# A change to a kernel

A Trainium2 kernel in raw Bass. Each change is traced through the code before it is run; then its result is given, and at the end why.

## The inputs

From the reference program:

~~~python
D_MODEL = 1024
BATCH = 1
SEQ = 256
DEPTH = 1
MIX_WIDTH = D_MODEL
HEAD_DIM = 64
ATTN_WIDTH = MIX_WIDTH // 2
GMLP_WIDTH = MIX_WIDTH - ATTN_WIDTH
N_ATTN_HEADS = ATTN_WIDTH // HEAD_DIM
N_GMLP_HEADS = GMLP_WIDTH // HEAD_DIM
GMLP_HEAD_DIM = GMLP_WIDTH // N_GMLP_HEADS
IN_PROJ_WIDTH = 3 * ATTN_WIDTH + 2 * GMLP_WIDTH
MOBA_BLOCK = 256
MOBA_TOPK = 3
Q_CHUNK = 32
GMLP_CHUNK = 128
D_FF = 2816
ROPE_THETA = 10000.0
NORM_EPS = 1e-6
N_MOD = 9
NEG_INF = -1e30
_first_inputs = first_inputs
_narrow_inputs = first_inputs
DEPTH_2 = 2
GRID_W = 64
CTX_LEN = 256
RMS_EPS = 1e-6
GN_EPS = 1e-6
NA_HEADS = 8
NA_HEAD_DIM = 64
NA_WIDTH = NA_HEADS * NA_HEAD_DIM
WIN_R = 8
WIN_C = 16
HY_WIDTH = D_MODEL - NA_WIDTH
HY_BANDS = 8
HY_EMB = 1 + 2 * HY_BANDS
HY_ORDER = 64
HY_TARGET = 1e-2
HY_FAST_PCT = 0.3
HY_SLOW_PCT = 1.5
EVEN_IN = 3 * NA_WIDTH + 3 * HY_WIDTH
EVEN_CAT = NA_WIDTH + HY_WIDTH
RET_HEADS = 4
RET_KEY_DIM = D_MODEL // RET_HEADS
RET_VAL_DIM = 2 * RET_KEY_DIM
def setup_inputs(seed=0):
    out = dict(first_inputs(seed))
    for name, value in second_inputs(seed + 1).items():
        if name != "x":
            out[name + "_2"] = value
    return out
def setup_inputs(seed=0):
    import zlib
    import numpy as np
    out = dict(_drawn_inputs(seed))
    spreads = {}
    factors = {'gmlp_ln_g': 3.032,
     'gmlp_ln_b': 2.913,
     'ctx_2': 24.954,
     'c_ctx_2': 15.047,
     'b_mod_2': 8.0,
     'norm_gain_2': 8.0,
     'na_q_gain_2': 64.0,
     'na_k_gain_2': 64.0,
     'na_rpb_2': 64.0,
     'hy_conv_b_2': 8.0,
     'hy_fw1_2': 8.0,
     'hy_fb1_2': 8.0,
     'hy_fw2_2': 7.957,
     'hy_fb2_2': 8.0,
     'hy_fw3_2': 7.97,
     'hy_fb3_2': 8.0,
     'hy_fw4_2': 7.992,
     'hy_freq_2': 8.0,
     'ret_logit_f_2': 43.832,
     'ret_logit_b_2': 43.352,
     'ret_in_2': 6.721,
     'ret_out_2': 6.771}
    for name, (base, spread) in spreads.items():
        noise = np.random.default_rng([zlib.crc32(name.encode()), seed]).standard_normal(out[name].shape)
        drawn = base * np.exp(spread * noise) if base else spread * noise
        out[name] = jnp.asarray(drawn.astype(out[name].dtype))
    for name, factor in factors.items():
        out[name] = (out[name] * factor).astype(out[name].dtype)
    return out
~~~

## The kernel

This version passes the check below. Parts that the changes do not touch are left out, as marked.

~~~python
from contextlib import ExitStack
import numpy as np
import concourse.bass as bass
from concourse import mybir
P = 128
D = 1024
SEQ = 256
N_FF = 2816
KD = D // P
KF = N_FF // P
EPS = 1e-6
F32 = mybir.dt.float32
# ... lines 13 to 16 left out
BLK = 2048
DBLK = 11 * P
CREDIT = 2
HEADS = 8
NEG = -1e30
ROUND = 12582912.0
VEC = {}
# ... lines 24 to 28 left out
    VEC[_n] = _at
# ... lines 30 to 42 left out
BASE, INFO = {}, {}
# ... lines 44 to 46 left out
    INFO[_n] = (_m, _b, _t)
    _at += _b
# ... lines 49 to 56 stand in the diff
ADA_BASE = {}
_at = ADA_FIRST
# ... lines 59 to 62 left out
NORMS = {}
# ... lines 64 to 66 left out
    NORMS[_n] = (_r, _c, _k)
# ... lines 68 to 99 left out
def y_before(name):
    r, base, _ = NORMS[name]
# ... lines 102 to 104 left out
SUMMED_NORMS = list(SUMMED.values())
# ... lines 106 to 116 left out
def two_blocks(nc, x_t, ctx_t, vec, w_t, w_d, w_ada, emb_t, fw1, fw23, fw4, window, dft, rope1, sgu_w, sgu_b,
               causal, na_bias, rope2, dist, consts, out_t):
    at = [nc.sbuf_usable_end - nc.sbuf_bytes_remaining]
    at[0] = (at[0] + 63) // 64 * 64
    end = nc.sbuf_usable_end
    def sb(name, shape, dt=F32):
        size = int(np.prod(shape[1:])) * 4
        t = nc.alloc_sbuf_tensor_at(name, shape, dt, offset=at[0])
        at[0] += (size + 31) // 32 * 32
        assert at[0] <= end, (name, at[0], end)
        return t
    X = sb("X", [P, KD, 512])
    small = sb("small", [P, 64])
    cact = sb("cact", [P, 32])
    at[0] += 128
    y_at = at[0]
    Yh = sb("Yh", [P, 4096], F32R)
    YhB = nc.alloc_sbuf_tensor_at("YhB", [P, 4096], F32R, offset=y_at - 64)
    V = sb("V", [P, NVEC])
    MOD = sb("MOD", [P, 216, 2])
    at[0] += 192
    yl_at = at[0]
    Yl = sb("Yl", [P, 4096], F32R)
    YlB = nc.alloc_sbuf_tensor_at("YlB", [P, 4096], F32R, offset=yl_at - 64)
    raw = sb("raw", [P, 2, BLK])
    whi = sb("whi", [P, 2, BLK], F32R)
    wlo = sb("wlo", [P, 2, BLK], F32R)
    ada = sb("ada", [P, 2, KD * P])
    ones = sb("ones", [P, P])
    ident = sb("ident", [P, P])
    TMP = sb("TMP", [P, 2, 512])
    SUM = TMP[:, 0, :]
    SQ = sb("SQ", [P, 2, 512])
    RS = sb("RS", [P, 512])
    at[0] = (at[0] + 64 - 128 + 255) // 256 * 256 + 128
    region = at[0]
# ... lines 153 to 162 left out
    FA = sb("FA", [64, 256]); FK = sb("FK", [64, 256]); FS = sb("FS", [64, 3, 256])
    WIN = sb("WIN", [P, 2, 512]); HN = sb("HN", [P, 2, 1024]); CS = sb("CS", [P, 1024])
    HF = nc.alloc_sbuf_tensor_at("HF", [P, 8, 512], F32, offset=y_at - 64)[:, :, 256:512]
    DF0 = nc.alloc_sbuf_tensor_at("DF0", [P, 8, 512], F32, offset=yl_at - 64)[:, 2:6, 256:512]
# ... lines 167 to 180 stand in the diff
    SW = sb("SW", [P, 8, P]); SBI = sb("SBI", [P, 4, P]); MG = sb("MG", [P, 8, 256]); VG = sb("VG", [P, 2, 512])
    ROT = sb("ROT", [P, 2, 256])
    S1 = sb("S1", [P, 2, 384]); P1 = sb("P1", [P, 2, 384]); PT1 = sb("PT1", [P, 2, 384])
    keys_of = (slice(0, 128), slice(128, 384))
# ... lines 185 to 193 left out
    at[0] = region - 64
# ... lines 195 to 208 left out
    def out_lo(kt):
        at = 512 * (kt // 4) + 256
# ... lines 211 to 217 left out
    Yh8, Yl8, YhB8, YlB8 = rhs_t(Yh), rhs_t(Yl), rhs_t(YhB), rhs_t(YlB)
    def row_view(name):
        return (YhB8, YlB8) if name in SHORT_ROWS else (Yh8, Yl8)
    def inner_of(name):
        return (HhB, HlB) if INFO[name][2] == 256 else (Hh, Hl)
    def vcol(name, i=0, rows=P):
        return V[0:rows, VEC[name] + i:VEC[name] + i + 1]
    def mod(which, n, chunk, stream):
        return MOD[:, 72 * which + 8 * n + chunk, stream:stream + 1]
# ... lines 227 to 232 left out
    sem = Sems()
    with ExitStack() as ctx:
        pg = [ps("pg0", [P, 2, 512]), ps("pg1", [P, 2, 512])]
        px = [ps(f"px{i}", [P, 2, 512]) for i in range(2)]
# ... lines 237 to 249 left out
        def norm_bank(name):
            return px[0] if name == "b1_0" else pg[0]
        def spectrum_bank(g):
            return (pg[0][:, 1, :], px[0][:, 0, :], px[0][:, 1, :], pg[1][:, 1, :])[g]
        def root_bank(name):
            return px[0][:, 1, :] if name == "b1_0" else pg[1][:, 0, :]
# ... lines 256 to 266 left out
        def _(sp):
            def unit(step, n):
                sp.wait_ge(sem["ada_used"], step + (n - 2 + CREDIT + 1))
                sp.dma_start(ada[:, n % 2, :], w_ada[bass.ds(step + n, 1), :, :].rearrange("a p n -> (a p) n"))\
# ... lines 271 to 278 stand in the diff
                for b, (kind, x) in enumerate(B1_IN):
                    n = base + b
                    sp.wait_ge(sem["lo_ready"], n - 2 + CREDIT + 1)
                    sp.dma_start(raw[:, n % 2, :], w_t[first + B1_AT[kind] + x, :, :]).then_inc(sem[f"raw{n % 2}_in"], 16)
# ... lines 283 to 295 left out
                    sp.wait_ge(sem["lo_ready"], n - 2 + CREDIT + 1)
                    sp.dma_start(raw[:, n % 2, :], w_t[first + L0_AT[kind] + x, :, :]).then_inc(sem[f"raw{n % 2}_in"], 16)
                    if b == 1:
                        sp.wait_ge(sem["pe_block"], CREDIT + base)
                        sp.dma_start(BD[:], consts[:, 2, :]).then_inc(sem["mix_in"], 16)
                    if b == 3:
                        sp.wait_ge(sem["ada_used"], ADA_BASE["l0_in"] + CREDIT)
# ... lines 303 to 310 left out
                    sp.wait_ge(sem["lo_ready"], n - 2 + CREDIT + 1)
                    sp.dma_start(raw[:, n % 2, :], w_t[first + b, :, :]).then_inc(sem[f"raw{n % 2}_in"], 16)
                    if b == 1:
                        sp.wait_ge(sem["pe_block"], CREDIT + base)
# ... lines 315 to 317 left out
                        sp.wait_ge(sem["ada_used"], 216 + CREDIT)
                        sp.dma_start(DIST, dist).then_inc(sem["dist_in"], 16)
            def load(name):
# ... lines 321 to 329 left out
                mode, blocks, _ = INFO[name]
# ... lines 331 to 335 left out
                def weights(j, u):
                    sp.wait_ge(sem["lo_ready"], j * 2 + (base + u - 2 + CREDIT + 1))
                    sp.dma_start(raw[:, u % 2, 0:size], src[bass.ds(j * 2 + (first + u), 1), :, :].rearrange("a p n -> (a p) n"))\
                        .then_inc(sem[f"raw{u % 2}_in"], 16)
                def units(j, u):
                    for k in range(rate):
                        unit(j * 2 * rate, ADA_BASE[name] + u * rate + k)
                if not rate:
# ... lines 344 to 349 stand in the diff
                    with sp.Fori(0, blocks // 2 - 1) as j:
                        weights(j, 1)
                        units(j, 0)
                        weights(j, 2)
# ... lines 354 to 368 left out
        def _(pool):
            pool.memset(ones[:], 1.0).then_inc(sem["ones_ready"], 1)
            pool.sem_inc(sem["square_used"], CREDIT)
# ... lines 372 to 375 left out
                pool.wait_ge(sem["square_ready"], base + 1)
# ... lines 377 to 379 left out
                    pool.wait_ge(sem["square_ready"], base + c + 1)
                    pool.wait_ge(sem["square_used"], base + c + CREDIT)
                    pool.tensor_tensor(SUM[:, 0:tokens], SUM[:, 0:tokens], SQ[:, c % 2, 0:tokens], ALU.add)\
                        .then_inc(sem["square_used"], 1)
# ... lines 384 to 387 left out
                pool.wait_ge(sem["hi_ready"], n + 1)
                pool.wait_ge(sem["lo_ready"], n + CREDIT)
# ... lines 390 to 392 left out
                ins.then_inc(sem["lo_ready"], 1)
# ... lines 394 to 412 left out
            def ctx_squares(k):
                c = (k + 1) // 2
                if k == 0:
                    pool.wait_ge(sem["ctx_in"], 16)
                    ins = pool.tensor_tensor(ctx_sum, X[:, 0, 256:512], X[:, 0, 256:512], ALU.mult)
                else:
                    pool.wait_ge(sem["ctx_pool"], k)
                    if k % 2:
                        ins = pool.tensor_tensor(ctx_square, X[:, c, 256:512], X[:, c, 256:512], ALU.mult)
                    else:
                        ins = pool.tensor_tensor(ctx_sum, ctx_sum, ctx_square, ALU.add)
                ins.then_inc(sem["ctx_pool"], 1)
# ... lines 425 to 435 stand in the diff
                                   HN[:, :, 512:1024].rearrange("p a (b n) -> p a b n", n=256), op).then_inc(sem["pool_unit"], 1)
            hidden_lo("b1_gu1")
# ... lines 438 to 449 stand in the diff
            pool.affine_select(out=SW[:, :, :], in_=SW[:, :, :], pattern=[[0, HEADS], [1, P]], compare_op=ALU.is_ge, fill=0.0,
                               base=0, channel_multiplier=-1).then_inc(sem["sgu_w_ready"], 1)
            for n in range(BASE["b1_in"] + 3, BASE["b1_in"] + 12):
                block_lo(n)
# ... lines 454 to 468 left out
            pool.wait_ge(sem["pe_block"], CREDIT + base)
            bias_load(0)
            bias_load(1)
            pool.wait_ge(sem["lo_ready"], base + 2 + CREDIT)
# ... lines 473 to 502 left out
        def _(act):
# ... lines 504 to 518 left out
            def hi_static(n, size):
                act.wait_ge(sem[f"raw{n % 2}_in"], (n // 2 + 1) * 16)
                act.wait_ge(sem["pe_block"], n - 2 + CREDIT + 1)
                act.activation(whi[:, n % 2, 0:size], raw[:, n % 2, 0:size], ACT.Copy).then_inc(sem["hi_ready"], 1)
            def hi_loop(n, step, size):
                act.wait_ge(sem[f"raw{n % 2}_in"], step * 8 + (n // 2 + 1) * 16)
                act.wait_ge(sem["pe_block"], step + (n - 2 + CREDIT + 1))
                act.activation(whi[:, n % 2, 0:size], raw[:, n % 2, 0:size], ACT.Copy).then_inc(sem["hi_ready"], 1)
            def nothing(j, u):
                pass
            def gate_evac(name):
                tokens = INFO[name][2]
                ev = EVAC[name][1]
                def evac(j, u):
                    act.wait_ge(sem["pe_block"], j * 2 + (BASE[name] + u + CREDIT + 1))
                    act.wait_ge(sem["dve_evac"], j * 2 + (ev + u - 1))
                    act.activation(SQ[:, u, 0:tokens], pg[u][:, 0, 0:tokens], ACT.Silu).then_inc(sem["gate_ready"], 1)
                    act.wait_ge(sem["dve_evac"], j * 2 + (ev + u + 1))
                    act.activation(inner_of(name)[0][:, bass.ds(j * 2 + u, 1), 0:tokens], TMP[:, u:u + 1, 0:tokens], ACT.Copy)\
                        .then_inc(sem["h_hi"], 1)
# ... lines 539 to 545 stand in the diff
                if name == "b1_1":
                    keep_spectrum(0)
                    keep_spectrum(1)
                act.wait_ge(sem["square_used"], base + k + CREDIT)
# ... lines 550 to 560 stand in the diff
                    act.wait_ge(sem["scaled"], base + c + 1)
                    for s, cols in streams(tokens):
                        ins = act.activation(row_view(name)[0][:, c + post, cols], TMP[:, c % 2, cols], ACT.Identity, bias=shift(c, s)) \
                            if shift else act.activation(row_view(name)[0][:, c + post, cols], TMP[:, c % 2, cols], ACT.Copy)
                    ins.then_inc(sem["y_hi"], 1)
# ... lines 566 to 572 left out
                act.wait_ge(sem["square_used"], base + 6 + CREDIT)
# ... lines 574 to 581 left out
                        act.activation(SQ[:, 1, 256:512], X[:, 7, 256:512], ACT.Square).then_inc(sem["square_ready"], 1)
                    if c == 5:
                        act.wait_ge(sem["square_used"], base + k + CREDIT)
                        act.activation(small[:, 18:20], px[1][:, 1, 0:2], ACT.Sqrt, bias=small[:, 0:1], scale=1.0 / D)\
                            .then_inc(sem["rms_ready"], 1)
# ... lines 587 to 589 left out
                            act.wait_ge(sem["pe_block"], n - 2 + CREDIT + 1)
                        part = slice(512 * (c - 4), 512 * (c - 3))
                        ins = act.activation(whi[:, n % 2, part], raw[:, n % 2, part], ACT.Copy)
                ins.then_inc(sem["hi_ready"], 1)
            def rest_hi(name, shift, chunks):
                for c in chunks:
                    act.wait_ge(sem["scaled"], NORMS[name][1] + c + 1)
                    act.activation(row_view(name)[0][:, c, 256:512], TMP[:, c % 2, 256:512], ACT.Identity, bias=shift(c, 1)).then_inc(sem["y_hi"], 1)
            def squares(name):
                mode, _, tokens = INFO[name]
                _, base, _ = NORMS[SUMMED[name]]
                done = EVAC[name][1]
                def evac(j, u):
# ... lines 603 to 611 left out
                        act.wait_ge(sem["square_used"], m + (base + CREDIT))
                        act.activation(SQ[:, :, 0:tokens], X[:, bass.ds(m, 2), 0:tokens], ACT.Square).then_inc(sem["square_ready"], 2)
# ... lines 614 to 617 left out
                    act.wait_ge(sem["square_used"], m + (base - 1 + CREDIT))
                    ins = act.activation(SQ[:, v:v + 1, 0:tokens], X[:, bass.ds(m, 1), 0:tokens], ACT.Square)
                    if name == "b1_down2":
# ... lines 621 to 661 stand in the diff
                    .then_inc(sem["filter_done"], 1)
            def ctx_hi(evac):
# ... lines 664 to 678 left out
            def merged_norm():
                r, base, _ = NORMS["final"]
                second("l0_gu1")
                act.wait_ge(sem["square_used"], base + 8 + CREDIT)
                act.activation(small[:, 16:18], pg[1][:, 0, 0:2], ACT.Sqrt, bias=small[:, 0:1], scale=1.0 / D).then_inc(sem["rms_ready"], 1)
                act.wait_ge(sem["rms_inverse"], wide.index("final") + 1)
                act.activation(small[:, 18:20], small[:, 22:24], ACT.Sqrt, bias=small[:, 0:1], scale=1.0 / D).then_inc(sem["rms_ready"], 1)
                for c in range(8):
                    act.wait_ge(sem["scaled"], base + c + 1)
                    act.activation(Yh8[:, c, 0:256], TMP[:, c % 2, 0:256], ACT.Identity, bias=mod(1, 0, c, 0)).then_inc(sem["y_hi"], 1)
            def ffn(blockname, i, tokens):
                which = ("b1", "l0", "l1").index(blockname)
                if blockname + str(i) == "l00":
                    merged_norm()
# ... lines 693 to 702 stand in the diff
                ahead(name, 4, ctx_hi(after) if name == "b1_down2" else after, True)
            ffn("b1", 0, 256)
            norm("b1_1", lambda c: X[:, c, 0:256], 256, lambda c, s: mod(0, 3, c, s), 0, "b1_in")
# ... lines 706 to 709 left out
                act.activation(whi[:, n % 2, :], raw[:, n % 2, :], ACT.Copy).then_inc(sem["hi_ready"], 1)
# ... lines 711 to 721 left out
            def att_exp(h):
# ... lines 723 to 725 left out
                for qt in range(2):
                    at = 4 + 2 * (h % 2) + qt
# ... lines 728 to 741 left out
                    act.activation(SQ4[:, h // 2, :], MG[:, h // 2, :], ACT.Square).then_inc(sem["square_ready"], 1)
# ... lines 743 to 779 left out
                act.activation(TMP4[:, c, :], MG[:, 4 + c, :], ACT.Square).then_inc(sem["square_ready"], 1)
            act.preload_act_table(ACT.Sqrt)
            r, base, _ = NORMS["merge"]
            act.wait_ge(sem["square_used"], base + 8 + CREDIT)
            act.activation(small[:, 16:20], pg[1][:, 1, 0:4], ACT.Sqrt, bias=small[:, 0:1], scale=1.0 / 512)\
                .then_inc(sem["rms_ready"], 1)
            b1_next_hi(9)
            for c in range(8):
                act.wait_ge(sem["scaled"], base + c + 1)
# ... lines 789 to 798 left out
                act.activation(whi[:, n % 2, :], raw[:, n % 2, :], ACT.Copy).then_inc(sem["hi_ready"], 1)
# ... lines 800 to 909 left out
                act.wait_ge(sem["pe_block"], n + CREDIT + 1)
# ... lines 911 to 941 left out
        def _(pe):
            pe.sem_inc(sem["pe_block"], CREDIT)
            def three(out, w_hi, w_lo, y_hi, y_lo, first, last):
                pe.matmul(out, w_hi, y_hi, start=first, stop=False)
                pe.matmul(out, w_hi, y_lo, start=False, stop=False)
                return pe.matmul(out, w_lo, y_hi, start=False, stop=last)
            def spread(columns):
                for bank, col in columns:
                    for kt in range(8):
                        m = pe.matmul(px[bank][:, kt // 4, P * (kt % 4):P * (kt % 4) + P],
                                      cact[:, 4 * kt + col:4 * kt + col + 1].broadcast_to([P, P]), ident[:, :],
                                      start=True, stop=True)
                m.then_inc(sem["c_spread"], 1)
# ... lines 955 to 962 left out
                pe.wait_ge(sem["lo_ready"], n + CREDIT + 1)
# ... lines 964 to 966 left out
                last.then_inc(sem["pe_block"], 1)
                pe.wait_ge(sem["lo_ready"], n + CREDIT + 2)
# ... lines 969 to 978 left out
                last.then_inc(sem["pe_block"], 1)
            def lead_total(name):
                r, base, k = NORMS[name]
                pe.wait_ge(sem["square_used"], base + k - 1 + CREDIT)
                units_done = {"l0_1": ADA_BASE["l0_in"], "l1_0": 216}
                if name in units_done:
                    pe.wait_ge(sem["ada_used"], units_done[name] + CREDIT)
# ... lines 986 to 999 left out
                pe.wait_ge(sem["square_ready"], base + k)
                for t in range(2):
                    m = pe.matmul(px[1][:, 1, t:t + 1], SQ[:, 1, 256 + P * t:256 + P * t + P], ones[:, 0:1], start=False, stop=(t == 1))
                m.then_inc(sem["square_used"], 1)
            def rest_turn(name):
                pe.wait_ge(sem["rms_inverse"], wide.index(name) + 1)
                for t in range(2):
                    m = pe.matmul(px[0][:, 1, P * t:P * t + P], small[:, 22 + t:23 + t].broadcast_to([P, P]), ident[:, :], start=True, stop=True)
                m.then_inc(sem["rms_spread"], 1)
# ... lines 1009 to 1021 left out
                    last.then_inc(sem["pe_block"], 1)
# ... lines 1023 to 1027 left out
                pe.wait_ge(sem["lo_ready"], n + CREDIT + 1)
                part = lead_products(name, 0, n, False)
                pe.wait_ge(sem["dve_evac"], ebase)
                pe.wait_ge(sem["lo_ready"], n + CREDIT + 2)
# ... lines 1032 to 1038 left out
                    pe.wait_ge(sem["y_lo"], base + kt + 1)
                    for half in range(2):
                        last = part(kt, half, second)
                last.then_inc(sem["pe_block"], 1)
# ... lines 1043 to 1045 left out
                last.then_inc(sem["pe_block"], 1)
# ... lines 1047 to 1058 left out
                                pe.wait_ge(sem["lo_ready"], j * 4 + (base + 2 * v + half + CREDIT + 1))
# ... lines 1060 to 1124 left out
            def turn_back(name, tokens):
                pe.wait_ge(sem["rms_inverse"], wide.index(name) + 1)
                for t in range(tokens // P):
                    m = pe.matmul(root_bank(name)[:, P * t:P * t + P], small[:, 20 + t:21 + t].broadcast_to([P, P]), ident[:, :],
                                  start=True, stop=True)
                m.then_inc(sem["rms_spread"], 1)
# ... lines 1131 to 1141 left out
            def merged_start():
# ... lines 1143 to 1148 left out
                def total(squares, first):
# ... lines 1150 to 1162 left out
                for col in (22, 20):
                    for t in range(2):
                        at = P * t + (0 if col == 22 else 256)
# ... lines 1166 to 1182 left out
            def ffn(blockname, i, tokens):
# ... lines 1184 to 1188 left out
                if blockname + str(i) == "l10":
                    lead_blocks("l1_0", "l1_gu1")
# ... lines 1191 to 1230 stand in the diff
                for b in range(2):
                    for jt in range(2):
# ... lines 1233 to 1700 left out
        def _(dve):
            count = [0]
            def link(ins):
# ... lines 1704 to 1711 stand in the diff
            def lo_static(n, size):
                dve.wait_ge(sem["hi_ready"], n + 1)
                dve.tensor_tensor(wlo[:, n % 2, 0:size], raw[:, n % 2, 0:size], whi[:, n % 2, 0:size].bitcast(F32), ALU.subtract)\
                    .then_inc(sem["lo_ready"], 1)
            def lo_loop(n, step, size):
                dve.wait_ge(sem["hi_ready"], step + (n + 1))
                dve.tensor_tensor(wlo[:, n % 2, 0:size], raw[:, n % 2, 0:size], whi[:, n % 2, 0:size].bitcast(F32), ALU.subtract)\
                    .then_inc(sem["lo_ready"], 1)
# ... lines 1720 to 1731 stand in the diff
                dve.wait_ge(sem[f"ada{n % 2}_in"], step * 8 + 16 * ((n - ADA_FIRST) // 2 + 1))
                slot = 56 + 4 * (n % 2)
                total, part = small[:, slot:slot + streams], small[:, slot + 2:slot + 3]
# ... lines 1735 to 1749 left out
            def units(name, step, u):
                rate = ADA_RATE.get(name, 0)
                for k in range(rate):
                    unit(step * rate, ADA_BASE[name] + u * rate + k, 1 if ADA_BASE[name] < 72 else 2)
# ... lines 1754 to 1757 left out
            def gain(which, n):
# ... lines 1759 to 1761 left out
                scale = MOD[:, 72 * which + 24 * n + 8:72 * which + 24 * n + 16, 0:ns]
# ... lines 1763 to 1805 left out
            def resid_evac(name, which, n):
                mode, _, tokens = INFO[name]
# ... lines 1808 to 1814 left out
                def evac(j, u):
# ... lines 1816 to 1823 left out
                    else:
                        dve.wait_ge(sem["pe_block"], j * 2 + (base + u + CREDIT + 1))
                        add(j * 4 + 2 * u, u, 0)
                        add(j * 4 + 2 * u + 1, u, 1).then_inc(sem["dve_evac"], 1)
# ... lines 1828 to 1836 stand in the diff
                if yb:
                    dve.wait_ge(sem["y_lo"], yb)
                def lo(c):
                    dve.wait_ge(sem["y_hi"], yb + c + 1)
                    for s, cols in streams(tokens):
                        hi_part = row_view(name)[0][:, c + post, cols].bitcast(F32)
                        if shift:
                            ins = dve.scalar_tensor_tensor(row_view(name)[1][:, c + post, cols], TMP[:, c % 2, cols], shift(c, s), hi_part,
# ... lines 1845 to 1848 left out
                for c in range(k):
                    if c >= 2:
                        dve.wait_ge(sem["y_lo"], yb + c - 1)
                    for s, cols in streams(tokens):
                        ins = dve.scalar_tensor_tensor(TMP[:, c % 2, cols], chunks_of(c)[:, cols], gain(c, s), inverse[:, cols], ALU.mult, ALU.mult)
                    ins.then_inc(sem["scaled"], 1)
# ... lines 1855 to 1862 stand in the diff
                r, base, k = NORMS[name]
                down = LEAD[name]
# ... lines 1865 to 1937 left out
            def merged_norm():
                r, base, _ = NORMS["final"]
# ... lines 1940 to 1963 left out
                for c in range(8):
                    ins = dve.scalar_tensor_tensor(X[:, c, 0:256], X[:, c, 0:256], vcol("norm_final", c), RS[:, 0:256], ALU.mult, ALU.mult)
                link(ins)
                dve.wait_ge(sem["lo_ready"], BASE["l0_gu1"] + 2 + CREDIT)
            def ffn(blockname, i, which, tokens, k):
                if blockname + str(i) == "l00":
                    merged_norm()
                elif blockname + str(i) == "l10":
# ... lines 1972 to 1982 stand in the diff
                half_gate(which, 2 * i)
                name = f"{blockname}_down{i + 1}"
                after = resid_evac(name, which, 6 * i + 2)
                ahead(name, 4, ctx_y(after) if name == "b1_down2" else after, True)
            dve.wait_ge(sem["vec_in"], 16)
            two_pi = 2.0 * np.pi
# ... lines 1989 to 2024 stand in the diff
            def b1_keep_v(i):
                x, tt = B1_IN[i // 2][1], i % 2
# ... lines 2027 to 2039 left out
            def att_maximum(h):
                at = 4 + 2 * (h % 2)
# ... lines 2042 to 2048 left out
            def att_scale(h):
                at = 12 + 2 * (h % 2)
# ... lines 2051 to 2505 left out
~~~

## The check

Each version is built for the chip and then run in the instruction-level simulator with its race detector on. The run must end, and the outputs must be finite and agree with the reference within bounds. A version can fail by a data race, a semaphore race, a deadlock, NaN or inf, wrong values, a read of memory that it has not written, or a refusal by the build. The simulator fills memory that was never written with NaN and refuses most reads of bytes that still belong to an earlier tile.

## Change 1, to the kernel above

~~~diff
--- before.py
+++ after.py
@@ -49,8 +49,8 @@
 NBLOCKS = _at
 ORDER = [p[0] for p in PHASES]
 ADA_FIRST = 16
-POOL_UNITS = (9, 11, 12, 13)
-DVE_UNITS = (0, 1, 2, 3, 4, 5, 6, 7, 8, 10, 14, 15)
+POOL_UNITS = (1, 10, 3, 13, 5, 7)
+DVE_UNITS = (8, 0, 9, 2, 11, 12, 4, 14, 6, 15)
 ADA_RATE = {"b1_gu1": 1, "b1_down1": 1, "b1_gu2": 1, "l0_gu1": 2, "l0_down1": 1,
             "l0_gu2": 2, "l0_down2": 1}
 ADA_MORE = {"b1_in": 18, "l0_down1": 2}
@@ -167,14 +167,9 @@
     taps = nc.alloc_sbuf_tensor_at("HP", [P, 22, 512], F32, offset=region - 64)
     def HP(part):
         return taps[:, 14 + 4 * part:18 + 4 * part, 256:512]
-    at[0] = region + 43776
-    ADA0 = sb("ADA0", [P, 11, KD * P])
-    ADA1 = nc.alloc_sbuf_tensor_at("ADA1", [P, 4, KD * P], F32, offset=y_at)
-    ADA2 = nc.alloc_sbuf_tensor_at("ADA2", [P, KD * P], F32, offset=yl_at)
+    FIRST = sb("FIRST", [P, 15, KD * P])
     def first_unit(n):
-        if n < 11:
-            return ADA0[:, n, :]
-        return ADA1[:, n - 11, :] if n < 15 else ADA2[:, :]
+        return FIRST[:, n, :] if n < 15 else ada[:, 1, :]
     over()
     QK1 = sb("QK1", [P, 8, 256]); VN1 = sb("VN1", [P, 2, 512]); GU = sb("GU", [P, 8, 256])
     ROPE1 = sb("ROPE1", [P, 2, 256]); ROT1 = sb("ROT1", [P, P]); CAU = sb("CAU", [P, 384])
@@ -271,8 +266,14 @@
                     .then_inc(sem[f"ada{n % 2}_in"], 16)
             sp.dma_start(V[:, :], vec).then_inc(sem["vec_in"], 16)
             sp.dma_start(ident[:, :], consts[:, 0, :]).then_inc(sem["const_in"], 16)
-            for n in range(ADA_FIRST):
-                sp.dma_start(first_unit(n), w_ada[n, :, :]).then_inc(sem[f"ada_first{n // 2}"], 16)
+            sp.dma_start(X[:, 0:4, 0:256], x_t[:, 0:4, :]).then_inc(sem["x_in"], 16)
+            sp.dma_start(X[:, 4:8, 0:256], x_t[:, 4:8, :]).then_inc(sem["x_more_in"], 16)
+            for c in range(8):
+                for n in (8 + c, c):
+                    sp.dma_start(first_unit(n), w_ada[n, :, :]).then_inc(sem[f"ada_first{n % 8}"], 16)
+                if c in (3, 4):
+                    u = c - 3
+                    sp.dma_start(raw[:, u, :], w_t[u, :, :]).then_inc(sem[f"raw{u}_in"], 16)
             def load_b1_in():
                 base = BASE["b1_in"]
                 first = sum(INFO[p][1] for p in ORDER[:ORDER.index("b1_in")] if INFO[p][0] != "d")
@@ -344,6 +345,15 @@
                     with sp.Fori(0, blocks // 2) as j:
                         weights(j, 0)
                         weights(j, 1)
+                    return
+                if name == "b1_gu1":
+                    with sp.Fori(0, blocks // 2 - 1) as j:
+                        units(j, 0)
+                        weights(j, 2)
+                        units(j, 1)
+                        weights(j, 3)
+                    units(blocks // 2 - 1, 0)
+                    units(blocks // 2 - 1, 1)
                     return
                 weights(0, 0)
                 if blocks > 2:
@@ -425,11 +435,24 @@
             for k, n in enumerate(POOL_UNITS):
                 if k == 0:
                     pool.wait_ge(sem["c_kept"], 1)
-                pool.wait_ge(sem[f"ada_first{n // 2}"], 32)
+                pool.wait_ge(sem[f"ada_first{n % 8}"], 32)
                 pool.tensor_tensor(first_unit(n), first_unit(n), CS[:, :], ALU.mult).then_inc(sem["pool_unit"], 1)
             pool.dma_start(DF0, dft[:, 0:2].rearrange("p a b n -> p (a b) n")).then_inc(sem["dft_in"], 16)
-            pool.wait_ge(sem["taps_used"], 1)
-            pool.wait_ge(sem["lo_ready"], CREDIT + 2)
+            def block_lo(n):
+                pool.wait_ge(sem["hi_ready"], n + 1)
+                for q in range(4):
+                    part = slice(512 * q, 512 * q + 512)
+                    ins = pool.tensor_tensor(wlo[:, n % 2, part], raw[:, n % 2, part], whi[:, n % 2, part].bitcast(F32), ALU.subtract)
+                ins.then_inc(sem["lo_ready"], 1)
+            pool.wait_ge(sem["lo_ready"], CREDIT + 1)
+            block_lo(1)
+            pool.wait_ge(sem["taps_copied"], 2)
+            pool.wait_ge(sem["filter_more_in"], 32)
+            pool.wait_ge(sem["ada_used"], ADA_FIRST + CREDIT)
+            for tt in range(2):
+                taps_of = HN[:, tt, :].rearrange("p (a n) -> p a n", a=2)
+                pool.tensor_tensor(taps_of, taps_of, WIN[:, tt:tt + 1, :].broadcast_to([P, 2, 512]), ALU.mult).then_inc(sem["taps_weighted"], 1)
+            pool.wait_ge(sem["taps_weighted"], 2)
             for part, op in ((0, ALU.add), (1, ALU.subtract)):
                 pool.tensor_tensor(HP(part).rearrange("p (a b) n -> p a b n", b=2),
                                    HN[:, :, 0:512].rearrange("p a (b n) -> p a b n", n=256),
@@ -438,12 +461,6 @@
             sum_squares("b1_1")
             pool.wait_ge(sem["filter_done"], 4)
             pool.dma_start(spectrum_dram.rearrange("p a b (c n) -> p (a b c) n", n=256), HF).then_inc(sem["spectrum_out"], 16)
-            def block_lo(n):
-                pool.wait_ge(sem["hi_ready"], n + 1)
-                for q in range(4):
-                    part = slice(512 * q, 512 * q + 512)
-                    ins = pool.tensor_tensor(wlo[:, n % 2, part], raw[:, n % 2, part], whi[:, n % 2, part].bitcast(F32), ALU.subtract)
-                ins.then_inc(sem["lo_ready"], 1)
             pool.wait_ge(sem["lo_ready"], BASE["b1_in"] + 2 + CREDIT)
             block_lo(BASE["b1_in"] + 2)
             pool.wait_ge(sem["mix_in"], 96)
@@ -539,7 +556,7 @@
                 return evac
             def norm(name, chunks_of, tokens, shift, post, following=None):
                 r, base, k = NORMS[name]
-                if name not in SUMMED_NORMS and name != "b1_0":
+                if name not in SUMMED_NORMS:
                     for c in range(k):
                         act.wait_ge(sem["square_used"], base + c - 1 + CREDIT)
                         act.activation(SQ[:, c % 2, 0:tokens], chunks_of(c), ACT.Square).then_inc(sem["square_ready"], 1)
@@ -550,11 +567,6 @@
                 n = tokens // P
                 act.activation(small[:, 16:16 + n], norm_bank(name)[:, 0, 0:n], ACT.Sqrt, bias=small[:, 0:1], scale=1.0 / D)\
                     .then_inc(sem["rms_ready"], 1)
-                if name == "b1_0":
-                    unit_sum(2)
-                    hi_static(0, BLK)
-                    unit_sum(3)
-                    hi_static(1, BLK)
                 if following:
                     second(following)
                 for c in range(k):
@@ -621,41 +633,74 @@
                         ins = act.activation(SQ[:, v, 256:512], X[:, m, 0:256], ACT.Square, scale=vcol("norm_final", m))
                     ins.then_inc(sem["square_ready"], 1)
                 return evac
+            act.preload_act_table(ACT.Silu)
             for t, src in ((EMB, emb_t), (FW1, fw1), (FW23, fw23)):
                 act.dma_start(t[:], src).then_inc(sem["filter_in"], 16)
-            act.dma_start(FW4[:], fw4).then_inc(sem["fw4_in"], 16)
-            act.dma_start(X[:, 0:4, 0:256], x_t[:, 0:4, :]).then_inc(sem["x_in"], 16)
-            act.dma_start(X[:, 4:8, 0:256], x_t[:, 4:8, :]).then_inc(sem["x_more_in"], 16)
             act.wait_ge(sem["vec_in"], 16)
             act.activation(cact[:, :], V[:, VEC["c"]:VEC["c"] + 32], ACT.Silu).then_inc(sem["cact_ready"], 1)
-            act.dma_start(WIN[:], window).then_inc(sem["window_in"], 16)
-            act.wait_ge(sem["c_spread"], 1)
-            act.activation(CS[:, :].rearrange("p (a n) -> p a n", a=2), px[1][:, :, :], ACT.Copy).then_inc(sem["c_kept"], 1)
-            def unit_sum(k):
-                n, total = POOL_UNITS[k], small[:, 40 + k:41 + k]
+            act.dma_start(FW4[:], fw4).then_inc(sem["filter_more_in"], 16)
+            act.dma_start(WIN[:], window).then_inc(sem["filter_more_in"], 16)
+            def first_square(c):
+                act.wait_ge(sem["square_used"], c - 1 + CREDIT)
+                act.activation(SQ[:, c % 2, 0:256], X[:, c, 0:256], ACT.Square).then_inc(sem["square_ready"], 1)
+            def first_sine(layer):
+                act.wait_ge(sem["small_ready"], layer + 2)
+                act.activation(FS[:, layer, :], pg[0][0:64, 0, 0:256], ACT.Sin).then_inc(sem["sine_ready"], 1)
+            def unit_sum(n):
+                k = POOL_UNITS.index(n)
+                total = small[:, 40 + k:41 + k]
                 act.wait_ge(sem["pool_unit"], k + 1)
                 act.activation(first_unit(n), first_unit(n), ACT.Copy, accum_out=total).then_inc(sem["unit_done"], 1)
                 act.wait_ge(sem["unit_done"], 2 * k + 1)
-                act.activation(MOD[:, n, 0:1], total, ACT.Identity, bias=V[:, VEC["b_mod"] + n:VEC["b_mod"] + n + 1])\
-                    .then_inc(sem["unit_done"], 1)
-            def first_square(c):
-                act.wait_ge(sem["square_used"], c - 1 + CREDIT)
-                act.activation(SQ[:, c % 2, 0:256], X[:, c, 0:256], ACT.Square).then_inc(sem["square_ready"], 1)
-            for layer in range(3):
-                act.wait_ge(sem["sine_arg"], layer + 1)
-                act.activation(FS[:, layer, :], FA[:, :], ACT.Sin).then_inc(sem["sine_ready"], 1)
-                if layer == 1:
-                    act.wait_ge(sem["x_in"], 16)
-                    for c in range(4):
-                        first_square(c)
+                if n < 8:
+                    ins = act.activation(MOD[:, n, 0:1], total, ACT.Identity, bias=V[:, VEC["b_mod"] + n:VEC["b_mod"] + n + 1])
+                else:
+                    act.wait_ge(sem["small_ready"], 1)
+                    ins = act.activation(MOD[:, n, 0:1], total, ACT.Identity, bias=small[:, 20 + n:21 + n], scale=vcol("norm_ffn1", n - 8))
+                ins.then_inc(sem["unit_done"], 1)
+            def first_hi(c):
+                act.wait_ge(sem["scaled"], c + 1)
+                if c in POOL_UNITS:
+                    act.wait_ge(sem["unit_done"], 2 * POOL_UNITS.index(c) + 2)
+                else:
+                    act.wait_ge(sem["ada_used"], CREDIT + DVE_UNITS.index(c) + 1)
+                act.activation(YhB8[:, c, 0:256], TMP[:, c % 2, 0:256], ACT.Identity, bias=mod(0, 0, c, 0)).then_inc(sem["y_hi"], 1)
+            act.wait_ge(sem["x_in"], 16)
+            first_square(0)
+            first_square(1)
+            act.wait_ge(sem["c_spread"], 1)
+            act.activation(CS[:, :].rearrange("p (a n) -> p a n", a=2), px[1][:, :, :], ACT.Copy).then_inc(sem["c_kept"], 1)
+            first_square(2)
+            first_square(3)
+            first_sine(0)
             act.wait_ge(sem["x_more_in"], 16)
-            first_square(4)
-            first_square(5)
-            unit_sum(0)
+            for c in range(4, 8):
+                first_square(c)
+            act.preload_act_table(ACT.Sqrt)
+            act.wait_ge(sem["square_used"], 8 + CREDIT)
+            act.activation(small[:, 16:18], pg[0][:, 1, 0:2], ACT.Sqrt, bias=small[:, 0:1], scale=1.0 / D).then_inc(sem["rms_ready"], 1)
+            act.preload_act_table(ACT.Silu)
+            first_sine(1)
             unit_sum(1)
-            first_square(6)
-            first_square(7)
-            act.preload_act_table(ACT.Sqrt)
+            unit_sum(10)
+            first_hi(0)
+            first_sine(2)
+            first_hi(1)
+            hi_static(0, BLK)
+            first_hi(2)
+            act.wait_ge(sem["filter_sum"], 4)
+            for tt in range(2):
+                act.activation(HN[:, tt, :].rearrange("p (a n) -> p a n", a=2), pg[tt][:, :, :], ACT.Copy).then_inc(sem["taps_copied"], 1)
+            unit_sum(3)
+            hi_static(1, BLK)
+            first_hi(3)
+            unit_sum(13)
+            first_hi(4)
+            unit_sum(5)
+            first_hi(5)
+            first_hi(6)
+            unit_sum(7)
+            first_hi(7)
             def keep_spectrum(g):
                 act.wait_ge(sem["taps_spectrum"], g + 1)
                 act.activation(HF[:, 2 * g:2 * g + 2, :], spectrum_bank(g).rearrange("p (b n) -> p b n", n=256), ACT.Copy, scale=1.0 / 256)\
@@ -693,10 +738,11 @@
                 elif blockname + str(i) == "l10":
                     lead_norm("l1_0", lambda c, s: mod(2, 0, c, s), "l1_gu1")
                     rest_hi("l1_0", lambda c, s: mod(2, 0, c, s), range(8))
-                else:
+                elif blockname + str(i) != "b10":
                     norm(f"{blockname}_{2 * i}", lambda c: X[:, c, 0:tokens], tokens,
-                         lambda c, s: mod(which, 6 * i, c, s), 0, f"{blockname}_gu{i + 1}" if blockname + str(i) != "b10" else None)
-                act.preload_act_table(ACT.Silu)
+                         lambda c, s: mod(which, 6 * i, c, s), 0, f"{blockname}_gu{i + 1}")
+                if blockname + str(i) != "b10":
+                    act.preload_act_table(ACT.Silu)
                 ahead(f"{blockname}_gu{i + 1}", 2, gate_evac(f"{blockname}_gu{i + 1}"))
                 name = f"{blockname}_down{i + 1}"
                 after = squares(name) if name in SUMMED else nothing
@@ -1191,40 +1237,63 @@
                     product("l1_gu1", 2)
                     product("l1_down1")
                     return
+                if blockname + str(i) == "b10":
+                    product("b1_gu1", 2)
+                    product("b1_down1")
+                    return
                 norm(f"{blockname}_{2 * i}", tokens)
                 if f"{blockname}_gu{i + 1}" in ("b1_gu2", "l0_gu2"):
                     spread([(1, 2), (0, 3)])
                 product(f"{blockname}_gu{i + 1}")
                 product(f"{blockname}_down{i + 1}")
-            pe.wait_ge(sem["cact_ready"], 1)
-            pe.wait_ge(sem["ones_ready"], 1)
-            pe.wait_ge(sem["const_in"], 16)
-            spread([(1, 0)])
             def first_sums(a, b):
                 for c in range(a, b):
                     pe.wait_ge(sem["square_ready"], c + 1)
                     for t in range(2):
-                        m = pe.matmul(norm_bank("b1_0")[:, 0, t:t + 1], SQ[:, c % 2, P * t:P * t + P], ones[:, 0:1],
+                        m = pe.matmul(pg[0][:, 1, t:t + 1], SQ[:, c % 2, P * t:P * t + P], ones[:, 0:1],
                                       start=(c == 0 and t == 0), stop=(c == 7 and t == 1))
                     m.then_inc(sem["square_used"], 1)
-            pe.wait_ge(sem["filter_in"], 48)
-            for layer in range(3):
+            def filter_layer(layer):
                 if layer:
                     pe.wait_ge(sem["sine_ready"], layer)
                 pe.matmul(pg[0][0:64, 0, 0:256], FW1[:, :] if layer == 0 else FW23[:, layer - 1, :],
                           EMB[:, :] if layer == 0 else FS[:, layer - 1, :], start=True, stop=True).then_inc(sem["filter_sum"], 1)
+            def first_block(u, chunks):
+                for kt in chunks:
+                    pe.wait_ge(sem["y_lo"], kt + 1)
+                    for half in range(2):
+                        w = slice(256 * kt + P * half, 256 * kt + P * half + P)
+                        last = three(pg[u][:, half, 0:256], whi[:, u, w], wlo[:, u, w], YhB8[:, kt, 0:256], YlB8[:, kt, 0:256], kt == 0, kt == 7)
+                if kt == 7:
+                    last.then_inc(sem["pe_block"], 1)
+            pe.wait_ge(sem["cact_ready"], 1)
+            pe.wait_ge(sem["const_in"], 16)
+            spread([(1, 0)])
+            pe.wait_ge(sem["ones_ready"], 1)
+            pe.wait_ge(sem["filter_in"], 48)
+            filter_layer(0)
             first_sums(0, 4)
+            filter_layer(1)
+            first_sums(4, 8)
+            turn_back("b1_0", 256)
+            filter_layer(2)
+            pe.wait_ge(sem["rms_ready"], 1)
             pe.wait_ge(sem["sine_ready"], 3)
-            pe.wait_ge(sem["fw4_in"], 16)
+            pe.wait_ge(sem["filter_more_in"], 32)
             for tt in range(2):
                 for half in range(2):
                     m = pe.matmul(pg[tt][:, half, :], FS[:, 2, P * tt:P * tt + P], FW4[:, 512 * half:512 * half + 512],
                                   start=True, stop=True)
             m.then_inc(sem["filter_sum"], 1)
-            first_sums(4, 8)
-            turn_back("b1_0", 256)
-            pe.wait_ge(sem["taps_used"], 1)
-            product("b1_gu1")
+            pe.wait_ge(sem["taps_copied"], 2)
+            pe.wait_ge(sem["lo_ready"], CREDIT + 1)
+            first_block(0, range(0, 4))
+            pe.wait_ge(sem["lo_ready"], CREDIT + 2)
+            first_block(1, range(0, 4))
+            for kt in (4, 5, 6, 7):
+                first_block(0, (kt,))
+                first_block(1, (kt,))
+            product("b1_gu1", 2)
             product("b1_down1")
             def taps_spectrum(g):
                 part, f = g // 2, g % 2
@@ -1704,8 +1773,7 @@
                 count[0] += 1
                 ins.then_inc(sem["dve_chain"], 1)
                 dve.wait_ge(sem["dve_chain"], count[0])
-            dve.memset(small[:, :], EPS).then_inc(sem["eps_ready"], 1)
-            dve.wait_ge(sem["eps_ready"], 1)
+            link(dve.memset(small[:, :], EPS))
             dve.sem_inc(sem["dve_evac"], CREDIT)
             dve.sem_inc(sem["lo_ready"], CREDIT)
             dve.sem_inc(sem["ada_used"], CREDIT)
@@ -1720,12 +1788,15 @@
             def first_units(*numbers):
                 for n in numbers:
                     k = DVE_UNITS.index(n)
-                    dve.wait_ge(sem[f"ada_first{n // 2}"], 32)
+                    dve.wait_ge(sem[f"ada_first{n % 8}"], 32)
                     w, total = first_unit(n).rearrange("p (a n) -> p a n", a=2), small[:, 56 + k % 2:57 + k % 2]
                     dve.tensor_tensor_reduce(w, w, px[1][:, :, :], 1.0, 0.0, ALU.mult, ALU.add, total).then_inc(sem["ada_sum"], 1)
                     dve.wait_ge(sem["ada_sum"], k + 1)
-                    dve.tensor_scalar(MOD[:, n, 0:1], total, V[:, VEC["b_mod"] + n:VEC["b_mod"] + n + 1], None, ALU.add)\
-                        .then_inc(sem["ada_used"], 1)
+                    if n < 8:
+                        ins = dve.tensor_scalar(MOD[:, n, 0:1], total, V[:, VEC["b_mod"] + n:VEC["b_mod"] + n + 1], None, ALU.add)
+                    else:
+                        ins = dve.tensor_scalar(MOD[:, n, 0:1], total, vcol("norm_ffn1", n - 8), small[:, 20 + n:21 + n], ALU.mult, ALU.add)
+                    ins.then_inc(sem["ada_used"], 1)
                     if k >= 1:
                         dve.wait_ge(sem["ada_used"], k + CREDIT)
             def unit(step, n, streams):
@@ -1828,9 +1899,8 @@
                 return evac
             def norm(name, chunks_of, tokens, gain, shift, post, following=None):
                 r, base, k = NORMS[name]
-                if name != "b1_0":
-                    dve.wait_ge(sem["rms_ready"], r + 1)
-                    dve.reciprocal(small[:, 20:20 + tokens // P], small[:, 16:16 + tokens // P]).then_inc(sem["rms_inverse"], 1)
+                dve.wait_ge(sem["rms_ready"], r + 1)
+                dve.reciprocal(small[:, 20:20 + tokens // P], small[:, 16:16 + tokens // P]).then_inc(sem["rms_inverse"], 1)
                 dve.wait_ge(sem["rms_spread"], wide.index(name) + 1)
                 inverse = root_bank(name)
                 yb = y_before(name)
@@ -1855,8 +1925,6 @@
                     if c:
                         lo(c - 1)
                 lo(k - 1)
-                if name == "b1_0":
-                    lo_static(1, BLK)
                 if following:
                     lo_static(BASE[following] + 1, BLK)
             def lead_norm(name, gate, gain, shift, following):
@@ -1972,11 +2040,10 @@
                     gain(2, 0)
                     lead_norm("l1_0", lambda s: mod(1, 8, 7, s), lambda c, s: mod(2, 1, c, s), lambda c, s: mod(2, 0, c, s), "l1_gu1")
                     rest("l1_0", lambda c, s: mod(2, 1, c, s), lambda c, s: mod(2, 0, c, s))
-                else:
+                elif blockname + str(i) != "b10":
                     gain(which, 2 * i)
                     norm(f"{blockname}_{2 * i}", lambda c: X[:, c, 0:tokens], tokens, lambda c, s: mod(which, 6 * i + 1, c, s),
-                         lambda c, s: mod(which, 6 * i, c, s), 0,
-                         f"{blockname}_gu{i + 1}" if blockname + str(i) != "b10" else None)
+                         lambda c, s: mod(which, 6 * i, c, s), 0, f"{blockname}_gu{i + 1}")
                 if f"{blockname}_gu{i + 1}" in ("b1_gu2", "l0_gu2"):
                     dve.wait_ge(sem["c_spread"], 2 if blockname == "b1" else 3)
                 ahead(f"{blockname}_gu{i + 1}", 2, hidden_evac(f"{blockname}_gu{i + 1}", k * KF))
@@ -1989,36 +2056,69 @@
             c1 = 6.28125
             c2 = float(np.round((two_pi - c1) * 2 ** 22) / 2 ** 22)
             c3 = two_pi - c1 - c2
-            for layer in range(3):
+            link(dve.tensor_scalar(small[:, 28:36], V[:, VEC["b_mod"] + 8:VEC["b_mod"] + 16], 1.0, None, ALU.add))
+            dve.tensor_tensor(small[:, 28:36], small[:, 28:36], V[:, VEC["norm_ffn1"]:VEC["norm_ffn1"] + 8], ALU.mult)\
+                .then_inc(sem["small_ready"], 1)
+            def sine_argument(layer):
+                arg = pg[0][0:64, 0, 0:256]
                 dve.wait_ge(sem["filter_sum"], layer + 1)
                 if layer:
                     dve.wait_ge(sem["sine_ready"], layer)
-                link(dve.tensor_scalar(FA[:, :], pg[0][0:64, 0, 0:256], vcol("ffn_vec", layer, 64), vcol("ffn_vec", 3, 64),
-                                       ALU.add, ALU.mult))
-                link(dve.tensor_scalar(FK[:, :], FA[:, :], 1.0 / two_pi, ROUND, ALU.mult, ALU.add))
+                link(dve.tensor_scalar(arg, arg, vcol("ffn_vec", layer, 64), vcol("ffn_vec", 3, 64), ALU.add, ALU.mult))
+                link(dve.tensor_scalar(FK[:, :], arg, 1.0 / two_pi, ROUND, ALU.mult, ALU.add))
                 link(dve.tensor_scalar(FK[:, :], FK[:, :], ROUND, None, ALU.subtract))
                 for part in (c1, c2, c3):
-                    link(dve.scalar_tensor_tensor(FA[:, :], FK[:, :], -part, FA[:, :], ALU.mult, ALU.add))
-                dve.tensor_scalar(FA[:, :], FA[:, :], 3.1415925, -3.1415925, ALU.min, ALU.max).then_inc(sem["sine_arg"], 1)
-                if layer == 0:
-                    dve.wait_ge(sem["c_kept"], 1)
-                first_units(2 * layer, 2 * layer + 1)
-            first_units(6, 7, 8)
-            dve.wait_ge(sem["window_in"], 16)
-            dve.wait_ge(sem["filter_sum"], 4)
-            for tt in range(2):
-                ins = dve.tensor_tensor(HN[:, tt, :].rearrange("p (a n) -> p a n", a=2), pg[tt][:, :, :],
-                                        WIN[:, tt:tt + 1, :].broadcast_to([P, 2, 512]), ALU.mult)
-            ins.then_inc(sem["taps_used"], 1)
-            first_units(10)
-            r, base, _ = NORMS["b1_0"]
-            dve.wait_ge(sem["rms_ready"], r + 1)
+                    link(dve.scalar_tensor_tensor(arg, FK[:, :], -part, arg, ALU.mult, ALU.add))
+                dve.tensor_scalar(arg, arg, 3.1415925, -3.1415925, ALU.min, ALU.max).then_inc(sem["small_ready"], 1)
+            def first_scale(c):
+                if 8 + c in POOL_UNITS:
+                    dve.wait_ge(sem["unit_done"], 2 * POOL_UNITS.index(8 + c) + 2)
+                else:
+                    dve.wait_ge(sem["ada_used"], CREDIT + DVE_UNITS.index(8 + c) + 1)
+                if c >= 2:
+                    dve.wait_ge(sem["y_lo"], c - 1)
+                dve.scalar_tensor_tensor(TMP[:, c % 2, 0:256], X[:, c, 0:256], mod(0, 1, c, 0), root_bank("b1_0")[:, 0:256], ALU.mult, ALU.mult)\
+                    .then_inc(sem["scaled"], 1)
+            def first_lo(c):
+                dve.wait_ge(sem["y_hi"], c + 1)
+                dve.scalar_tensor_tensor(YlB8[:, c, 0:256], TMP[:, c % 2, 0:256], mod(0, 0, c, 0), YhB8[:, c, 0:256].bitcast(F32),
+                                         ALU.add, ALU.subtract).then_inc(sem["y_lo"], 1)
+            sine_argument(0)
+            dve.wait_ge(sem["small_ready"], 1)
+            dve.wait_ge(sem["c_spread"], 1)
+            first_units(8, 0)
+            sine_argument(1)
+            first_units(9)
+            dve.wait_ge(sem["rms_ready"], 1)
             dve.reciprocal(small[:, 20:22], small[:, 16:18]).then_inc(sem["rms_inverse"], 1)
-            first_units(14, 15)
+            sine_argument(2)
+            dve.wait_ge(sem["rms_spread"], 1)
+            first_scale(0)
+            first_scale(1)
+            first_units(2)
+            first_lo(0)
+            first_lo(1)
+            first_scale(2)
+            first_units(11)
+            first_lo(2)
             lo_static(0, BLK)
+            first_scale(3)
+            first_units(12)
+            first_lo(3)
+            first_scale(4)
+            first_units(4)
+            first_scale(5)
+            first_lo(4)
+            first_units(14)
+            first_scale(6)
+            first_lo(5)
+            first_units(6, 15)
+            first_lo(6)
+            first_scale(7)
+            first_lo(7)
             dve.wait_ge(sem["unit_done"], 2 * len(POOL_UNITS))
-            dve.sem_inc(sem["ada_sum"], len(POOL_UNITS))
-            dve.sem_inc(sem["ada_used"], len(POOL_UNITS))
+            dve.sem_inc(sem["ada_sum"], ADA_FIRST - len(DVE_UNITS))
+            dve.sem_inc(sem["ada_used"], ADA_FIRST - len(DVE_UNITS))
             ffn("b1", 0, 0, 256, 0)
             gain(0, 1)
             norm("b1_1", lambda c: X[:, c, 0:256], 256, lambda c, s: mod(0, 4, c, s), lambda c, s: mod(0, 3, c, s), 0, "b1_in")
~~~

### Trace

1. Hunks in order.
- Unit lists: POOL (1,10,3,13,5,7), DVE (8,0,9,2,11,12,4,14,6,15).
- `ADA0/1/2` become `FIRST` [P,15,1024]; unit 15 moves to `ada[:, 1, :]`.
- SP: X loads, units in pairs (8+c, c) on `ada_first{n % 8}`, `raw` blocks 0 and 1.
- SP: a `b1_gu1` loop without weights 0 and 1.
- Pool: `block_lo(1)`, window multiply of `HN`, new waits `taps_copied`, `filter_more_in`, `ada_used`, `taps_weighted`; `block_lo` defined earlier.
- ACT `norm`: `b1_0` cases removed. ACT prologue rewritten: Sin from `pg[0]` bank 0, Sqrt from `pg[0]` bank 1, `HN` copies, `first_hi`. ACT `ffn` skips the b10 norm.
- PE: `first_sums` into `pg[0][:, 1]`, `filter_layer`, `first_block`, `product("b1_gu1", 2)`.
- DVE: memset linked, gain folded into units, `b1_0` cases removed, sine argument in place in PSUM, `first_scale`, `first_lo`.

2. Unit loads. `ada_first{c}` counts units 8+c and c, one DMA each, so 32 means both landed. Counts: 6 + 10 = 16 = `ADA_FIRST`, and `ADA_FIRST - len(DVE_UNITS)` = 6. `small[:, 20 + n]` for n = 8..15 is columns 28..35, written by the two new DVE lines; totals use 40..45 and 56..57; the reciprocal uses 20..21. These ranges are disjoint. DVE waits `small_ready` 1 before `first_units(8, 0)`; ACT waits it before its n ≥ 8 read.

3. Can the SP loop overwrite unit 15 in `ada[:, 1]`? `unit` waits `ada_used` ≥ n − 2 + 2 + 1. `ADA_BASE` starts at `ADA_FIRST`, so n = 16 needs 17 and n = 17 needs 18. DVE reaches 2 + 10 = 12, then adds 6 in one step to 18 after unit 15. Both loads follow that step. `weights(j, 2)` waits `lo_ready` 3 and `weights(j, 3)` waits 4 at j = 0; Pool's `block_lo(1)` waits `lo_ready` 3, so increments to 3 (DVE) and 4 (Pool) come in a fixed order.

4. `FIRST` is 61,440 bytes and is allocated after `CS`, before `over()`. The sizes on lines 153 to 162 are left out, so no total and no exact overlap with `HP` can be formed. Pool writes `HP` only after `ada_used` ≥ 18, which follows `unit_done` 12, so every unit has been read. PE's `first_block` needs `y_lo` 8 for `pe_block` 3, so hidden writes follow `first_lo(7)`.

5. Bank 0 of `pg[0]`, the sine chain. `small_ready` runs 1 (bias), 2, 3, 4 (arguments 0, 1, 2), all from DVE. `first_sine(layer)` waits layer + 2. PE `filter_layer(layer)` waits `sine_ready` ≥ layer; DVE waits `filter_sum` ≥ layer + 1. PE, DVE and ACT take the bank in turn, and FW4 waits `sine_ready` 3. DVE writes fp32, with one PSUM tensor input per instruction, which the Trainium skill (PSUM — Partial Sum Buffer) allows.

6. Bank 1 of `pg[0]`. `first_sums` has one `start=True` at c = 0, t = 0; the `start=True` of `filter_layer(1)` lands in bank 0 and clears bits of that bank only. ACT's Sqrt waits `square_used` 8 + 2 = 10, the last increment. FW4 overwrites bank 1 after `rms_ready` 1. `first_block` waits `taps_copied` 2 before reusing `pg[0]` and `pg[1]`.

7. Does the prologue cycle? PE: `filter_layer(1)` needs Sin 0, which ACT issues after squares 0..3 and the `CS` copy. Square 2 needs `square_used` 3, given by `first_sums(0, 4)`, which precedes `filter_layer(1)`. Square 4 needs 5 (sum 2), square 5 needs 6 (sum 3), square 6 needs 7 (sum 4, after `filter_layer(1)`). Sin 0 precedes all of these. `turn_back` needs the reciprocal, which follows `sine_argument(1)` and the Sqrt. `sine_argument(2)` needs `filter_layer(2)`, which follows `turn_back` and Sin 1. Each wait is met by an earlier step.

8. Later ordering on ACT and DVE. `first_scale(0)` needs `ada_used` 3, `first_scale(1)` needs 5 (unit 9, index 2). `first_hi(0)` needs 4; `first_hi(1)` needs `unit_done` 2. `first_scale(2)` needs `unit_done` 4 (unit 10). `first_lo(2)` needs `first_hi(2)`, which follows `hi_static(0)`. `first_hi(3)` follows `hi_static(1)`, which needs only the raw load. `first_scale(5)` needs `unit_done` 8, so Pool unit 13; Pool runs all six units before `block_lo(1)`. `first_lo(7)` needs `unit_sum(7)`, Pool unit index 5. No cycle forms. `TMP[:, c % 2]` is rewritten after `y_lo` ≥ c − 1, the reader of chunk c − 2.

9. Bank `px[1]`: can two engines read it together? PE `spread([(1, 0)])` writes both banks of `px[1]` and increments `c_spread`. ACT waits `c_spread` 1 and copies `px[1][:, :, :]` to `CS`, incrementing `c_kept`. DVE's `first_units` reads `px[1][:, :, :]` in `tensor_tensor_reduce`. The removed loop held `if layer == 0: dve.wait_ge(sem["c_kept"], 1)` before the first unit; the new code has `dve.wait_ge(sem["c_spread"], 1)` instead.

10. What else orders DVE's unit 8 behind the copy? Its waits so far are `vec_in`, `dve_chain`, `filter_sum` 1, `small_ready` 1, `c_spread` 1 and `ada_first0` 32. `filter_sum` 1 comes from `filter_layer(0)`, which PE issues after waits on `cact_ready`, `const_in`, `ones_ready` and `filter_in`; none follows the copy. ACT reaches the copy only after `x_in`, square 0 and square 1. The first DVE wait that implies the copy is `filter_sum` 2 in `sine_argument(1)`, through Sin 0, and it comes after units 8 and 0. Nothing holds the copy behind those units either. So ACT's read and two DVE reads cover the same two banks, all four quadrants, unordered. The Trainium skill (PSUM — Partial Sum Buffer) states that two engines on one bank and quadrant collide, reads against reads included.

11. Remaining places. `eps` in `small[:, 0:1]` reaches ACT's Sqrt through `small_ready` 2 in `first_sine(0)`. DVE's read of `X` follows `rms_ready`, which follows ACT's waits on both X loads. `px[0]` bank 1 is written by `turn_back` and read by DVE alone after `rms_spread` 1. Pool's `HN` multiply is in SBUF and waits for copies and window. `filter_more_in` is waited only at its full 32. Gain: total·g + (b + 1)·g matches a folded scale; `gain` itself is left out. `preload_act_table(ACT.Silu)` before Sin: the Trainium skill does not say which set holds sin.

12. Weighing. Counts, loop bounds and wait chains close in steps 2 to 8. The one fault in the printed lines is the lost `c_kept` wait: the missing order exists on every schedule and comes in the first microseconds, before any later phase. Space and the read-against-read reporting stay uncertain. The version is expected to fail by a PSUM bank conflict on `px[1]` between ACT's `CS` copy and DVE's units 8 and 0.

Verdict before the run: it fails with a data race (chance of passing: 25 in 100).

### Result

The version failed with a data race.

~~~text
PsumBankConflict: PSUM bank conflict (core 0): DVE READ(px1) and the earlier Activation READ(px1) both use PSUM bank 6, partitions 0-31, and nothing orders them: the earlier instruction is Activation instruction #9 and engine DVE is only synchronized with Activation instructions through #4.
Prior Instruction I-1653 : ACT Activation wait:S[c_spread]>=1 out=[dt.float32@CS_80_set:[[1024, 128], [1, 1024]]] in=[dt.float32@px1_set:[[1024, 128], [1, 1024]], 0, 1, 0] func=ActivationFunctionType.Copy  update:S[c_kept]++1
Current Instruction I-11438 : DVE TENSOR_TENSOR_REDUCE wait:S[ada_first0]>=32 out=[dt.float32@FIRST_84_set+8192:[[15360, 128], [1, 1024]], dt.float32@small_50_set+56:[[64, 128], [1, 1]]] in=[dt.float32@FIRST_84_set+8192:[[15360, 128], [1, 1024]], dt.float32@px1_set:[[1024, 128], [1, 1024]], 0, 1] isa_opcode=174 verify=True op_name=TENSOR_TENSOR_REDUCE rd1_en=True subdim=0 shape=CustomDveShape.TTSS imm2=0.0 row=1 perf_max=0 stateful=False 
~~~

## Trying a fix

Steps 9 and 10 found this fault. The message's earlier `Activation READ(px1)` is the copy that increments `c_kept`; its `TENSOR_TENSOR_REDUCE` waiting `ada_first0` 32 is unit 8, and bank 6 lies in `px[1]`. DVE must wait `c_kept` 1 instead of `c_spread` 1.

~~~diff
--- before.py
+++ after.py
@@ -2086,5 +2086,5 @@
             sine_argument(0)
             dve.wait_ge(sem["small_ready"], 1)
-            dve.wait_ge(sem["c_spread"], 1)
+            dve.wait_ge(sem["c_kept"], 1)
             first_units(8, 0)
             sine_argument(1)
~~~

The copy follows `c_spread`, so `c_kept` orders unit 8 and every later unit behind both PE's spread and ACT's read. ACT reaches the copy after `x_in` and two squares, whose credits Pool supplies, so no DVE result is awaited and no cycle forms. No count or space changes. The remaining risk is a later fault hidden by this early stop, likely in the overlap of `FIRST`, `WIN` or `HN` with left-out tiles. Chance of passing: 77 in 100.

The patched version passed the check.

The run confirms that the `c_kept` wait closes the reported race, and that no later fault shows in the check; it was not run on a chip. The patch cures the fault. It gives up letting units 8 and 0 start while ACT still copies `px[1]`, an overlap that the collision rule forbids. The forecast named an overlap with left-out tiles as the likely place of a hidden fault; the check showed no fault there.

## Why change 1 failed

The deciding rule is in the Trainium skill (PSUM — Partial Sum Buffer): two engines may not use one bank and quadrant at once. `c_spread` reports only the writer, so it releases both readers together. Before the change, DVE's wait on `c_kept` put its reads behind ACT's copy. A chip would be harmed if the reads overlap in time: the same page reports a collision error and mostly wrong data for colliding readers.

The trace in hindsight. The forecast was right, and for the reported cause. Steps 9 and 10 decided it, and they hold. Step 8 is wrong that `hi_static(1)` needs only the raw load: it also waits `pe_block` 2, which PE's starting credits meet, so the conclusion there stands. Step 12's doubt about read-against-read reporting is settled: the check stops on two reads. Step 4 rested on left-out sizes, and step 11 on the unprinted `gain` and on the table set for Sin. The patched version differs from the failing one in one wait only, so the space and the folded gain hold in the check.

To carry over. When a change swaps a wait on one reader's semaphore for a wait on the writer's, check whether a second engine uses the same PSUM bank and quadrant. Two engines that read or write one bank and quadrant need an order between themselves, even when both only read; an order behind the matmul is not enough.
